# A change to a kernel

A Trainium2 kernel in Tile. Each change is traced through the code before it is run; then its result is given, and at the end why.

## The inputs

From the reference program:

~~~python
D_MODEL = 1024
BATCH = 1
SEQ = 256
DEPTH = 2
N_MIXERS = 2
N_HEADS = 16
HEAD_DIM = D_MODEL // N_HEADS
BLOCK_Q = 128
POOL_WINDOWS = (2, 4, 8, 16)
N_POOL_GROUPS = len(POOL_WINDOWS)
POOL_GROUP = D_MODEL // N_POOL_GROUPS
D_FF = 2816
PLE_DIM = 256
EPS = 1e-6
N_MIXERS_2 = 3
HEAD_DIM_2 = 64
N_HEADS_2 = D_MODEL // HEAD_DIM_2
D_FF_2 = 4 * D_MODEL
ROPE_THETA = 10000.0
NORM_EPS = 1e-6
NEG_INF = -1e30
NSA_KV_GROUPS = 4
NSA_CMP_LEN = 32
NSA_CMP_STRIDE = 16
NSA_CMP_HIDDEN = 4 * HEAD_DIM_2
NSA_SEL_LEN = 64
NSA_TOP_N = 16
NSA_WINDOW = 512
NSA_SEL_QBLOCK = 32
NSA_FORCE_BONUS = 1000.0
FOX_QBLOCK = 128
SWA_KV_HEADS = 2
SWA_WINDOW = 128
BAND_QBLOCK = 128
N_LAYERS_A = len(range(0, DEPTH, N_MIXERS_2))
N_LAYERS_B = len(range(1, DEPTH, N_MIXERS_2))
N_LAYERS_C = len(range(2, DEPTH, N_MIXERS_2))
_drawn_inputs = setup_inputs
def setup_inputs(seed=0):
    out = dict(first_inputs(seed))
    for name, value in second_inputs(seed + 1).items():
        if name != "x":
            out[name + "_2"] = value
    return out
def setup_inputs(seed=0):
    import zlib
    import numpy as np
    out = dict(_drawn_inputs(seed))
    spreads = {}
    factors = {'q_norm': 4.208, 'k_norm': 4.619, 'norm_ple': 5.321}
    for name, (base, spread) in spreads.items():
        noise = np.random.default_rng([zlib.crc32(name.encode()), seed]).standard_normal(out[name].shape)
        drawn = base * np.exp(spread * noise) if base else spread * noise
        out[name] = jnp.asarray(drawn.astype(out[name].dtype))
    for name, factor in factors.items():
        out[name] = (out[name] * factor).astype(out[name].dtype)
    return out
~~~

## The kernel

This version passes the check below. Parts that the changes do not touch are left out, as marked.

~~~python
# ... lines 1 to 4 stand in the diff
import concourse.tile as tile
from concourse import mybir
from concourse._compat import with_exitstack
F32 = mybir.dt.float32
F32R = mybir.dt.float32r
BF16 = mybir.dt.bfloat16
I32 = mybir.dt.int32
AF = mybir.ActivationFunctionType
ALU = mybir.AluOpType
AX = mybir.AxisListType
PSUM = bass.MemoryType.PSUM
P = 128
T = 256
D = 1024
# ... lines 19 to 24 left out
DH = 64
H = 16
# ... lines 27 to 29 left out
NCMP = 15
FILL = 36
FILL0 = 20
# ... lines 33 to 40 stand in the diff
    def __init__(self, ctx, tc, d):
        self.tc, self.nc, self.d = tc, tc.nc, d
        pool = lambda name, bufs, **k: ctx.enter_context(tc.tile_pool(name=name, bufs=bufs, **k))
        self.cp = pool("cp", 1)
# ... lines 45 to 49 left out
        self.np = pool("np", 2)
        self.sp = pool("sp", 4)
        self.ps = pool("ps", 1, space=PSUM)
# ... lines 53 to 57 left out
        self.acc, self.nsq = None, 0
        self.marks = [()]
        self.relief = None
# ... lines 61 to 67 stand in the diff
    def restream(self, stream, banks):
        self.streams[stream] = [0] + [f"b{i}" for i in banks]
# ... lines 70 to 74 left out
        return self.ps.tile([P, 512], F32, tag=self.turn(stream), name=stream)
    def slot(self, stream, shape, dt):
        return self.hp.tile(shape, dt, tag=self.turn(stream), name=stream)
    def tmp(self, shape, dt, name):
        return self.tp.tile(shape, dt, tag="t", name=name)
    def gain(self, g, k):
        return self.gains[:, g * KD + k : g * KD + k + 1]
    def const(self, c, n):
        return self.cst[:, c : c + n]
    def setup(self):
        nc, cp = self.nc, self.cp
        self.gains = cp.tile([P, NGAIN * KD], F32, name="gains")
        self.cst = cp.tile([P, NCONST], F32, name="cst")
# ... lines 88 to 94 stand in the diff
        self.load_table(LOGEXP)
# ... lines 96 to 102 stand in the diff
        xv = self.d["xT"].rearrange("p (k t) -> p k t", k=KD)
        raw = self.wr.tile([P, 2048], F32, tag="wr", name="raw0")
        for k in range(0, KD, 2):
            t = cp.tile([P, 2, T], F32, name=f"x{k}")
            nc.sync.dma_start(t, xv[:, k : k + 2])
            nc.sync.dma_start(raw[:, k * 256 : (k + 2) * 256], self.d["ffn1_gu"][0, 0, :, k * 256 : (k + 2) * 256])
            self.x += [t[:, 0], t[:, 1]]
        self.early = raw
    def setup_rest(self):
# ... lines 112 to 119 stand in the diff
        n = ap.shape[-1]
        raw = self.early
        if raw is None:
            raw = self.wr.tile([P, 2048], F32, tag="wr", name=f"{name}_r")
# ... lines 124 to 127 left out
        hi = self.wh.tile([P, 2048], F32R, tag="wh", name=f"{name}_h")
        lo = self.wl.tile([P, 2048], F32R, tag="wl", name=f"{name}_l")
        step = -(-n // parts)
        self.marks.append(self.marks[-1])
        with ExitStack() as st:
            for m in self.waits.pop(len(self.marks), ()) + (self.marks[-4] if len(self.marks) > 3 else ()):
# ... lines 134 to 141 left out
    def mark(self, *ins):
        self.marks[-1] = ins
    def act(self, out, src, func, **k):
        if self.table is None:
            return self.nc.scalar.activation(out, src, func, **k)
        with self.tc.issue_after(self.table.ins):
            self.last_act = self.nc.scalar.activation(out, src, func, **k)
# ... lines 149 to 154 stand in the diff
            with self.tc.issue_after(self.last_act.ins):
                self.table = nc.scalar.preload_act_table_set(name)
    def split(self, hi, lo, src):
        a = self.nc.scalar.activation(hi, src, AF.Copy)
        return a, self.nc.vector.tensor_tensor(lo, src, hi.bitcast(F32), ALU.subtract)
    def mm3(self, out, ah, al, bh, bl, start, stop):
        mm = self.nc.tensor.matmul
        mm(out, ah, bh, start=start, stop=False)
        mm(out, ah, bl, start=False, stop=False)
        mm(out, al, bh, start=False, stop=stop)
    def proj(self, out, w, ncol, m0, m=P):
        hi, lo = w
# ... lines 167 to 170 left out
        hi, lo = w
        ts = slice(t * P, (t + 1) * P)
        mm = self.nc.tensor.matmul
# ... lines 174 to 178 left out
    def rsqrt(self, y, v, t):
        nc = self.nc
        nc.vector.tensor_scalar(y.bitcast(I32), v.bitcast(I32), -0.5, float(0x5F3759DF), op0=ALU.mult, op1=ALU.add)
        self.newton(y, v, t, 3)
    def newton(self, y, v, t, n):
        nc = self.nc
        for _ in range(n):
            nc.vector.tensor_tensor(t, y, y, ALU.mult)
            nc.vector.scalar_tensor_tensor(t, t, -0.5, v, op0=ALU.mult, op1=ALU.mult)
            i = nc.vector.scalar_tensor_tensor(y, t, 1.5, y, op0=ALU.add, op1=ALU.mult)
        return i
    def warm(self, n):
        ps = self.bank("w")
        with ExitStack() as st:
            if self.last_mm is not None:
# ... lines 194 to 215 stand in the diff
            self.last_mm = nc.tensor.matmul(ps[:, :T], self.ones, a, start=i == 0, stop=i == len(self.acc) - 1)
# ... lines 217 to 235 stand in the diff
        for t in range(2):
# ... lines 237 to 250 stand in the diff
        self.mark(hi, lo())
        if g != G_FFN1:
            self.square_acc(self.x[k], self.nc.gpsimd)
# ... lines 254 to 263 left out
        hi, lo = t[:, 0], t[:, 1]
# ... lines 265 to 280 left out
    def ffn(self, gu, down, g_next, first=False):
        nc = self.nc
        self.assign(w=("b", range(8)), hid=("h", range(22)))
# ... lines 284 to 290 stand in the diff
            w = self.wload(gu[i], f"gu{i}", dmas=4 if first and i == 1 else 1)
            if i == 0 and first:
# ... lines 293 to 299 stand in the diff
            t = self.tmp([P, 2, T], F32, "gus")
            for j in range(2):
# ... lines 302 to 314 left out
    def add_x(self, m, ps, s, g_next):
        x = self.x[m]
        self.nc.vector.scalar_tensor_tensor(x, ps[:, :T], s, x, op0=ALU.mult, op1=ALU.add)
        self.done(m, g_next)
    def down(self, w, hid, ks, fin):
        for c in range(D // 256):
            ps = [self.bank("w") for _ in range(2)]
            k0 = 0
            for n in ks:
                hi, lo = self.wload(w[c, :, k0 * 256 : (k0 + n) * 256], "dn")
                for j in range(2):
                    for k in range(n):
                        s = slice(k * 256 + j * P, k * 256 + j * P + P)
                        h = hid[k0 + k]
                        self.mm3(
                            ps[j][:, :T], hi[:, s], lo[:, s], h[:, 0], h[:, 1], k0 + k == 0, k0 + k == len(hid) - 1
                        )
                k0 += n
# ... lines 333 to 346 stand in the diff
            for s in range(2):
                w = self.wload(wqkv[s * 4 + c], f"qk{s}")
                ps = self.bank("w")
                raw = self.slot("raw", [P, 2, 256], F32)
                for t in range(2):
                    self.proj_tok(ps[:, t * 256 : (t + 1) * 256], w, t)
                for t in range(2):
# ... lines 354 to 360 stand in the diff
                self.rsqrt(f[:, 2], f[:, 1], f[:, 3])
                n = self.slot("qkn", [P, 2, 256], F32)
                nc.vector.tensor_tensor(
                    n.rearrange("p t (h e) -> p (t h) e", e=DH),
# ... lines 365 to 368 left out
                pt = self.bank("a")
                for hh in range(2):
                    for t in range(2):
# ... lines 372 to 383 stand in the diff
            for t in range(2):
                self.proj_tok(ps[:, t * 256 : (t + 1) * 256], w, t)
# ... lines 386 to 409 stand in the diff
        a = self.slot("za", [P, 384], F32)
        self.act(a, zz, AF.Abs)
        self.act(a, a, AF.Exp, scale=-1.0)
        l = self.slot("zl", [P, 384], F32)
# ... lines 414 to 422 stand in the diff
        mm(po[r, 0:T], v[:, 0, hs], w[:, 0:256], start=True, stop=False)
        mm(po[r, P:T], v[:, 1, hs], w[:, 256:384], start=False, stop=True)
    def pool_mix(self, win, wgrp, g_next):
        nc = self.nc
        self.assign(
# ... lines 428 to 436 stand in the diff
                ps = self.bank("w")
                self.proj(ps[:, :T], w, 256, j * P)
                u = self.slot("u", [P, 16 + T], F32)
                nc.gpsimd.memset(u[:, :16], 0.0)
                nc.vector.tensor_tensor(u[:, 16:], ps[:, :T], r, ALU.mult)
                eng = nc.gpsimd if j else nc.vector
# ... lines 443 to 466 left out
    def ple(self, pT, wgate, wproj, g_next):
        nc = self.nc
        self.assign(w=("b", range(8)), pp=("h", (0, 1)))
        pr = self.tmp([P, 2, T], F32, "praw")
        nc.sync.dma_start(pr, pT.rearrange("p (k t) -> p k t", k=2))
# ... lines 472 to 478 stand in the diff
            w = self.wload(wgate[c], "pg")
            for j in range(2):
# ... lines 481 to 495 left out
    def post(self, w, hid, ks, g, g_next):
        with self.tc.tile_pool(name="mp", bufs=8) as mp:
            self.post_norm(mp, w, hid, ks, g, g_next)
    def post_norm(self, mp, w, hid, ks, g, g_next):
        nc = self.nc
        self.assign(w=("b", range(8)))
# ... lines 502 to 515 stand in the diff
                for i in range(len(tiles) + 1):
                    for k, done in ((tiles[i : i + 1], False), (tiles[max(i - 1, 0) : i], True)):
                        for k in k:
                            with ExitStack() as st:
                                if last is not None:
# ... lines 521 to 527 stand in the diff
            return
        self.warm(FILL)
# ... lines 530 to 532 left out
        hi, lo, last = {}, {}, None
        with ExitStack() as st:
            for i, k in steps:
                if last is not None:
# ... lines 537 to 543 stand in the diff
                    hi[k], lo[k] = self.norm_hi(k, g_next)
                else:
                    last = lo[k]()
                    st.close()
                    self.mark(hi[k], last)
                    self.square_acc(self.x[k], nc.gpsimd)
# ... lines 550 to 556 stand in the diff
            for j in range(2):
                ps = self.bank("w")
                self.proj(ps[:, :T], w, 256, j * P)
                t = self.tmp([P, 2, T], F32, "ups")
                nc.vector.scalar_tensor_tensor(t[:, 0], ps[:, :T], 0.0, r, op0=ALU.max, op1=ALU.mult)
                h = self.slot("hid2", [P, 2, T], F32R)
                nc.scalar.activation(t[:, 1], t[:, 0], AF.Square)
                self.mark(*self.split(h[:, 0], h[:, 1], t[:, 1]))
                hid.append(h)
        self.post(down, hid, (8, 8, 8, 8), g, g_next)
# ... lines 567 to 573 stand in the diff
        nc.gpsimd.tensor_tensor(t[:, 0], t[:, 0], self.rot[:, R_COS : R_COS + T], ALU.mult)
        nc.vector.tensor_tensor(dst, t[:, 0], t[:, 1], ALU.add)
    def compress(self, i, tok):
        nc = self.nc
        win = self.slot("win", [P, 2, 8, 4 * NCMP], F32)
        for gp in range(2):
            sw = self.bank("c")
# ... lines 581 to 583 left out
            for odd in range(2):
                for par in range(2):
                    src = tok[gp] if odd == par else sws
# ... lines 587 to 589 left out
                    for jh in range(2):
                        (nc.gpsimd if par else nc.vector).tensor_tensor(
                            win[pr, jh, :, g * NCMP : (g + 1) * NCMP],
                            sv[:, :, jh : jh + NCMP],
                            self.pos[pr, i, jh * 8 : (jh + 1) * 8, None].to_broadcast([DH, 8, NCMP]),
                            ALU.add,
                        )
# ... lines 597 to 616 stand in the diff
        y = hT[:, :, : 4 * NCMP]
        self.act(y, x, AF.Exp, scale=-1.0)
# ... lines 619 to 622 left out
    def nsa(self, g, g_next):
        with self.tc.tile_pool(name="nsa", bufs=1) as ap:
            o = self.nsa_heads(ap)
        self.post(self.d["nsa_out"], o, (8,), g, g_next)
# ... lines 627 to 664 stand in the diff
            for j in range(2):
                i = 2 * c + j
                gp, rr = divmod(i, 4)
                ps = self.bank("w")
# ... lines 669 to 675 stand in the diff
        tok = []
        for gp in range(2):
            ps = self.bank("w")
            self.proj(ps[:, :T], w, 256, gp * P)
# ... lines 680 to 684 left out
            tok.append(t)
        toks.append(tok)
    def nsa_keys(self, i, c0, r, kT):
        w = self.wload(self.d["nsa_kv"][i], "ks")
# ... lines 689 to 695 stand in the diff
        v = self.slot("vs", [P, 2, 256], F32)
        for t in range(2):
            self.proj_tok(ps[:, t * 256 : (t + 1) * 256], w, t)
        for t in range(2):
            self.nc.scalar.activation(v[:, t], ps[:, t * 256 : (t + 1) * 256], AF.Copy, scale=rc[:, t : t + 1])
        vv.append(v)
# ... lines 702 to 704 left out
        ps = self.bank("w")
# ... lines 706 to 710 left out
        pt = self.bank("w")
# ... lines 712 to 715 left out
    def compress_keys(self, tok, w2, kT):
        nc = self.nc
        hT = self.compress(0, tok)
        pk = self.bank("c")
        for par in range(2):
            for k in range(2):
                rhs = hT[:, k, : 4 * NCMP].rearrange("p (a b c) -> p a b c", a=2, b=2)[:, :, par]
                nc.tensor.matmul(
                    pk[DH * par : DH * (par + 1), 0 : 2 * NCMP].rearrange("p (a c) -> p a c", a=2),
# ... lines 725 to 731 stand in the diff
        pv = self.bank("c")
        for gg in range(4):
            for k in range(2):
                nc.tensor.matmul(
# ... lines 736 to 763 stand in the diff
            cm = sc[:, 0:288].rearrange("p (t c) -> p t c", t=2)[:, :, 0:16]
            red = nc.vector.tensor_reduce
            red(nmx[:, c : c + 2], cm, axis=AX.X, op=ALU.max, negate=True)
            red(nmx[:, c + 2 : c + 3], sc[:, 16:144], axis=AX.X, op=ALU.max, negate=True)
# ... lines 768 to 787 left out
        for e in range(2):
            h = 4 * (2 * gp + e) + rr
            fv = f[:, 6 * e : 6 * e + 6].rearrange("p (b t) -> p b t", b=3)
            nc.vector.tensor_tensor(fv, fv, gate[:, :, h].rearrange("p t b -> p b t"), ALU.mult)
# ... lines 792 to 809 stand in the diff
                eng.tensor_scalar(p[:, 0:128], p[:, 0:128], f[:, c : c + 1], None, op0=ALU.mult)
                eng.tensor_scalar(p[:, 128:384], p[:, 128:384], f[:, c + 1 : c + 2], None, op0=ALU.mult)
                self.pv(po[rs], p, v, gs, False, last, nc.vector if last else nc.scalar)
        oh = self.slot("on", [P, 2, T], F32R)
        self.split(oh[:, 0], oh[:, 1], po[:, :T])
        return oh
    def pv(self, po, p, v, cols, first, last, eng):
        nc = self.nc
        pt = self.bank("a")
# ... lines 819 to 828 left out
    def fox(self, g, g_next):
        with self.tc.tile_pool(name="fox", bufs=1) as ap:
            o = self.fox_heads(ap)
        self.post(self.d["fox_out"], o, (8,), g, g_next)
# ... lines 833 to 845 stand in the diff
        ps = self.bank("w")
# ... lines 847 to 849 left out
        one = ap.tile([16, T], F32, name="fone")
        cb = ap.tile([P, T], BF16, name="cb")
# ... lines 852 to 855 left out
        self.act(b, b, AF.Ln, bias=1.0)
        nc.vector.scalar_tensor_tensor(b, a, 0.0, b, op0=ALU.min, op1=ALU.subtract)
        nc.gpsimd.memset(one, 1.0)
        nc.vector.tensor_tensor_scan(a, one, b, 0.0, op0=ALU.mult, op1=ALU.add)
        nc.gpsimd.memset(cb, 0.0)
        cp = ap.tile([16, T], BF16, name="cpart")
# ... lines 862 to 866 left out
        sel = ap.tile([P, H], BF16, name="sel")
        nc.vector.tensor_copy(sel, self.const(C_SEL, H))
        nsel = ap.tile([P, H], BF16, name="nsel")
        nc.vector.tensor_scalar(nsel, self.const(C_SEL, H), -1.0, None, op0=ALU.mult)
        o = []
        for c in range(4):
# ... lines 873 to 885 left out
            v = self.slot("fv", [P, 2, 256], F32)
            for t in range(2):
                self.proj_tok(ps[:, t * 256 : (t + 1) * 256], w, t)
            for t in range(2):
# ... lines 890 to 916 stand in the diff
        st = self.sp.tile([P, 6], F32, tag="fst", name="fst")
        p = self.slot("fp", [P, 384], F32)
        for t, sl in ((0, slice(0, 128)), (1, slice(128, 384))):
            nc.vector.tensor_reduce(st[:, t : t + 1], s[:, sl], axis=AX.X, op=ALU.max, negate=True)
            self.act(p[:, sl], s[:, sl], AF.Exp, bias=st[:, t : t + 1], accum_out=st[:, 2 + t : 3 + t])
        nc.vector.reciprocal(st[:, 4:6], st[:, 2:4])
        for t, sl in ((0, slice(0, 128)), (1, slice(128, 384))):
            eng = nc.vector if end else nc.gpsimd
            eng.tensor_scalar(p[:, sl], p[:, sl], st[:, 4 + t : 5 + t], None, op0=ALU.mult)
        hc = h % 4
        self.pv(po[rs], p, v, slice(hc * DH, (hc + 1) * DH), True, True, nc.vector if e else nc.scalar)
# ... lines 928 to 957 left out
def _consts():
# ... lines 959 to 963 left out
    end = np.arange(16)[None, :] * 16 + 31
    for t, o in ((0, C_MC), (1, C_CM1)):
        c[:, o : o + 16] = np.where((end <= i + t * P) & (end < 16 * NCMP + 31), 0, NEG)
    c[:, C_MC + 16 : C_MC + 144] = np.where(j > i, NEG, 0)
    c[:, C_MS : C_MS + P] = np.where(i >= j, NEG, 0)
    for g, w in enumerate(WINS):
        c[:, C_CNT + 16 * g : C_CNT + 16 * (g + 1)] = f(1) / np.minimum(np.arange(16) + 1, w).astype(f)
# ... lines 971 to 976 stand in the diff
    i, j = np.arange(P)[:, None], np.arange(P)[None, :]
    c = np.zeros((P, NROPE), f)
    for m in range(P):
        if m % DH < DH // 2:
# ... lines 981 to 1044 left out
~~~

## The check

Each version is built for the chip and then run in the instruction-level simulator with its race detector on. The run must end, and the outputs must be finite and agree with the reference within bounds. A version can fail by a data race, a semaphore race, a deadlock, NaN or inf, wrong values, a read of memory that it has not written, or a refusal by the build. The simulator fills memory that was never written with NaN and refuses most reads of bytes that still belong to an earlier tile. Tile gives a tile its slot at its first write; tiles of one tag take their slots in the order in which the code first writes them, while other ready work may be reordered; a deadlock over slots is found when the kernel is built.

## Change 1, to the kernel above

~~~diff
--- before.py
+++ after.py
@@ -1,4 +1,3 @@
-import math
 from contextlib import ExitStack, contextmanager
 import numpy as np
 import concourse.bass as bass
@@ -33,8 +32,8 @@
 LOGEXP = "natural_log_exp_and_others"
 G_FFN1, G_MIX, G_FFN2, G_PLE, G_2, G_POOL = 0, 2, 4, 6, 8, 16
 NGAIN = 17
-C_ID, C_NT, C_MC, C_MS, C_CM1, C_CNT, C_SEL, C_VM = 0, 128, 256, 400, 528, 544, 608, 624
-NCONST = 625
+C_ID, C_NT, C_MC, C_MS, C_CM1, C_CNT, C_SEL, C_VM, C_II = 0, 128, 256, 400, 528, 544, 608, 624, 625
+NCONST = 685
 R_ROT, R_SWAP, R_COS, R_SIN = 0, 128, 256, 512
 NROPE = 768
 class Net:
@@ -61,7 +60,7 @@
         self.waits = {}
         self.last_mm = None
         self.last_hi = None
-        self.table = None
+        self.table, self.loaded = None, None
         self.last_act = None
     def assign(self, **streams):
         self.streams = {k: [0] + [f"{v[0]}{i}" for i in v[1]] for k, v in streams.items()}
@@ -88,7 +87,8 @@
         self.qkg = cp.tile([P, 2], F32, name="qkg")
         self.ident = self.const(C_ID, P)
         self.ones = cp.tile([P, P], F32, name="ones")
-        self.negones = cp.tile([P, P], F32, name="negones")
+        self.nt = cp.tile([P, P], F32R, name="nt")
+        self.negones = cp.tile([P, P], F32R, name="negones")
         self.eps = cp.tile([P, 1], F32, name="eps")
         self.identb = cp.tile([P, P], BF16, name="identb")
         self.maskb = cp.tile([P, 288], BF16, name="maskb")
@@ -96,7 +96,6 @@
         self.fill = cp.tile([P, T], BF16, name="fill")
         nc.gpsimd.memset(self.fill, 1.0)
         nc.gpsimd.memset(self.ones, 1.0)
-        nc.gpsimd.memset(self.negones, -1.0)
         nc.gpsimd.memset(self.eps, EPS)
         nc.scalar.dma_start(self.gains, self.d["gains"])
         self.x = []
@@ -112,8 +111,11 @@
         nc = self.nc
         nc.sync.dma_start(self.cst, self.d["consts"])
         nc.sync.dma_start(self.qkg, self.d["qk_gain"])
-        self.nc.vector.tensor_copy(self.identb, self.ident)
-        self.nc.vector.tensor_copy(self.maskb, self.const(C_MC, 288))
+        nc.vector.tensor_copy(self.identb, self.ident)
+        nc.vector.tensor_copy(self.maskb, self.const(C_MC, 288))
+        nc.vector.tensor_scalar(self.qkg[:, :1], self.qkg[:, :1], DH**-0.5, None, op0=ALU.mult)
+        nc.scalar.activation(self.nt, self.const(C_NT, P), AF.Copy)
+        nc.scalar.activation(self.negones, self.ones, AF.Copy, scale=-1.0)
     def wload(self, ap, name, parts=4, dmas=1):
         nc = self.nc
         eng = nc.gpsimd if self.relief == len(self.marks) else nc.vector
@@ -149,6 +151,9 @@
         return self.last_act
     def load_table(self, name):
         nc = self.nc
+        if name == self.loaded:
+            return
+        self.loaded = name
         if self.last_act is None:
             self.table = nc.scalar.preload_act_table_set(name)
         else:
@@ -194,22 +199,28 @@
                 st.enter_context(self.tc.issue_after(self.last_mm.ins))
             for _ in range(n):
                 self.nc.tensor.matmul(ps[:, :T], self.fill[:, :P], self.fill, start=True, stop=True)
-    def square_acc(self, src, eng, rows=1, tail=0):
+    def square_acc(self, src, eng, rows=1, tail=0, own=False):
         nc = self.nc
         i = self.nsq % KD
         if i == 0:
             self.acc = []
         self.nsq += 1
         apart = i < rows or i >= KD - tail
-        sq = self.np.tile([P, T], F32, tag="acc" if i < rows else "sq", name="sq", bufs=2 if i < rows else 3)
-        self.last_sq = nc.scalar.activation(sq, src, AF.Square)
+        if i >= rows and tail:
+            sq = self.tmp([P, T], F32, "sq")
+        else:
+            sq = self.np.tile([P, T], F32, tag="acc" if i < rows else "sq", name="sq", bufs=2 if i < rows else 3)
+        if own:
+            self.last_sq = eng.tensor_tensor(sq, src, src, ALU.mult)
+        else:
+            self.last_sq = nc.scalar.activation(sq, src, AF.Square)
         if apart:
             self.acc.append(sq)
         else:
             acc = self.acc[i % rows]
             eng.tensor_tensor(acc, acc, sq, ALU.add)
         return self.last_sq
-    def rstd_bc(self, fast=False, hold=None):
+    def rstd_bc(self, hold=None):
         nc = self.nc
         ps = self.bank("n" if "n" in self.streams else "w")
         for i, a in enumerate(self.acc):
@@ -217,19 +228,15 @@
         v = self.np.tile([P, T], F32, tag="nv", name="nv", bufs=1)
         t = self.np.tile([P, T], F32, tag="nt", name="nt", bufs=1)
         r = self.np.tile([P, T], F32, tag="nr", name="nr")
-        if fast:
-            self.act(t, ps[:, :T], AF.Ln, scale=1.0 / D, bias=self.eps)
-            e = self.act(r, t, AF.Exp, scale=-0.5)
+        self.act(t, ps[:, :T], AF.Ln, scale=1.0 / D, bias=self.eps)
+        e = self.act(r, t, AF.Exp, scale=-0.5)
         nc.vector.tensor_scalar(v, ps[:, :T], 1.0 / D, EPS, op0=ALU.mult, op1=ALU.add)
-        if fast:
-            i = self.newton(r, v, t, 1)
-            if hold is not None:
-                for k in range(3):
-                    self.waits[len(self.marks) + hold + k] = (e, i)
-        else:
-            self.rsqrt(r, v, t)
+        i = self.newton(r, v, t, 1)
+        if hold is not None:
+            for k in range(3):
+                self.waits[len(self.marks) + hold + k] = (e, i)
         return r
-    def rstd_col(self, fast=False):
+    def rstd_col(self):
         nc = self.nc
         ps = self.bank("n" if "n" in self.streams else "w")
         (a,) = self.acc
@@ -237,14 +244,10 @@
             nc.tensor.matmul(ps[:, t : t + 1], a[:, t * P : (t + 1) * P], self.ones[:, :1], start=True, stop=True)
         s = self.sp.tile([P, 6], F32, tag="rc", name="rc")
         v, t, r = s[:, 0:2], s[:, 2:4], s[:, 4:6]
-        if fast:
-            self.act(t, ps[:, 0:2], AF.Ln, scale=1.0 / D, bias=self.eps)
-            self.act(r, t, AF.Exp, scale=-0.5)
+        self.act(t, ps[:, 0:2], AF.Ln, scale=1.0 / D, bias=self.eps)
+        self.act(r, t, AF.Exp, scale=-0.5)
         nc.vector.tensor_scalar(v, ps[:, 0:2], 1.0 / D, EPS, op0=ALU.mult, op1=ALU.add)
-        if fast:
-            self.newton(r, v, t, 1)
-        else:
-            self.rsqrt(r, v, t)
+        self.newton(r, v, t, 1)
         return r
     def norm_in(self, k, g):
         hi, lo = self.norm_hi(k, g)
@@ -284,7 +287,7 @@
         if first:
             self.warm(FILL0)
         else:
-            r = self.rstd_bc(True)
+            r = self.rstd_bc()
             self.load_table("silu_and_others")
         hid = []
         for i in range(KF):
@@ -293,7 +296,7 @@
                 with self.tc.issue_after(self.last_hi.ins):
                     for k in range(KD):
                         self.square_acc(self.x[k], nc.vector if k % 2 else nc.gpsimd, 2)
-                r = self.rstd_bc(True)
+                r = self.rstd_bc()
                 self.load_table("silu_and_others")
             if i == 3 and first:
                 self.setup_rest()
@@ -333,14 +336,20 @@
             for j in range(2):
                 fin(c * 2 + j, ps[j])
     def stick(self, wqkv, wo, g_next):
+        with self.tc.tile_pool(name="stick", bufs=1) as ap:
+            o = self.stick_heads(ap, wqkv)
+        self.down(wo, o, (8,), lambda m, ps: self.add_x(m, ps, 1.0, g_next))
+    def stick_heads(self, ap, wqkv):
         nc = self.nc
         self.assign(
             w=("b", range(6)), z=("b", (3, 4, 5)), a=("b", (6,)), o=("b", (7,)), n=("b", (6, 7)),
-            raw=("h", (0, 1)), sqh=("h", (2, 3)), qkn=("h", (4, 5)), qkTs=("h", (6, 7, 8, 9)), v=("h", (10, 11)),
-            za=("h", (12, 13)), zl=("h", (14, 15)), zs=("h", (16, 17)), zw=("h", (18, 19)), os=("h", range(20, 28)),
+            raw=("h", (0, 1)), sqh=("h", (2, 3)), qkn=("h", (4, 5)), qkTs=("h", (6, 7, 8, 9, 32, 33)),
+            v=("h", (10, 11)),
+            za=("h", (12, 13)), zl=("h", (14, 15)), zs=("h", (16, 17)), zw=("h", (18, 19)),
+            zp=("h", (28, 29, 30, 31)), os=("h", range(20, 28)),
         )
         self.load_table(LOGEXP)
-        rc = self.rstd_col(True)
+        rc = self.rstd_col()
         o = []
         for c in range(4):
             qk = []
@@ -354,7 +363,7 @@
                     nc.scalar.activation(raw[:, t], ps[:, t * 256 : (t + 1) * 256], AF.Copy, scale=rc[:, t : t + 1])
                 sq = self.slot("sqh", [P, 8, DH], F32)
                 rawh = raw.rearrange("p t (h e) -> p (t h) e", e=DH)
-                nc.scalar.activation(sq, rawh, AF.Square)
+                nc.gpsimd.tensor_tensor(sq, rawh, rawh, ALU.mult)
                 f = self.sp.tile([P, 4, 8], F32, tag="f", name="f")
                 nc.vector.tensor_reduce(f[:, 0], sq, axis=AX.X, op=ALU.add)
                 nc.vector.tensor_scalar(f[:, 1], f[:, 0], 1.0 / DH, EPS, op0=ALU.mult, op1=ALU.add)
@@ -372,12 +381,19 @@
                         nc.tensor.transpose(
                             pt[:, hh * T + t * P : hh * T + (t + 1) * P], n[:, t, hh * P : (hh + 1) * P], self.ident
                         )
-                tt = self.slot("qkTs", [P, 2, T], F32)
-                nc.vector.tensor_scalar(
-                    tt.rearrange("p a t -> p (a t)"), pt, self.qkg[:, s : s + 1], None if s else DH**-0.5,
-                    op0=ALU.mult, **({} if s else {"op1": ALU.mult}),
-                )
-                qk.append(tt)
+                parts = [self.slot("qkTs", [P, 2, T], F32R) for _ in range(2)]
+                parts += [ap.tile([P, 2, T], F32R, tag="ql", name="ql", bufs=2)] if s == 0 else []
+                for e in range(2):
+                    rs, other = slice(DH * e, DH * (e + 1)), slice(DH * (1 - e), DH * (2 - e))
+                    src, g = pt[rs].rearrange("p (a t) -> p a t", a=2), self.qkg[rs, s : s + 1]
+                    nc.scalar.activation(parts[e][rs], src, AF.Copy, scale=g)
+                    if s == 0:
+                        nc.gpsimd.tensor_copy(parts[e][other], parts[e][rs])
+                    nc.vector.scalar_tensor_tensor(
+                        parts[e][other] if s else parts[2][rs], src, g, parts[e][rs].bitcast(F32),
+                        op0=ALU.mult, op1=ALU.subtract,
+                    )
+                qk.append(parts)
             w = self.wload(wqkv[8 + c], "v")
             ps = self.bank("w")
             v = self.slot("v", [P, 2, 256], F32)
@@ -386,24 +402,27 @@
             for t in range(2):
                 nc.scalar.activation(v[:, t], ps[:, t * 256 : (t + 1) * 256], AF.Copy, scale=rc[:, t : t + 1])
             self.restream("w", (0, 1, 2))
+            if c == 3:
+                self.restream("z", (4, 5, 6, 3))
             for hh in range(2):
                 po = self.bank("o")
                 for e in range(2):
-                    self.stick_head(po, qk[0][:, hh], qk[1][:, hh], v, 2 * hh + e, e)
+                    self.stick_head(po, qk[0][e][:, hh], qk[0][2][:, hh], qk[1][e][:, hh], v, 2 * hh + e, e)
                 oh = self.slot("os", [P, 2, T], F32R)
                 self.split(oh[:, 0], oh[:, 1], po[:, :T])
                 o.append(oh)
-        self.down(wo, o, (8,), lambda m, ps: self.add_x(m, ps, 1.0, g_next))
-    def stick_head(self, po, qT, kT, v, hc, e):
+        return o
+    def stick_head(self, po, qh, ql, ks, v, hc, e):
         nc = self.nc
         mm = nc.tensor.matmul
         r = slice(DH * e, DH * (e + 1))
         ms = self.maskb[:, 144:272]
-        nt = self.const(C_NT, P)
         z = self.bank("z")
         z0, z1 = z[:, 0:256], z[:, 256:384]
-        mm(z0, kT[r, 0:P], qT[r, :], start=True, stop=False)
-        mm(z1, kT[r, P:T], qT[r, P:T], start=False, stop=False)
+        mm(z0, ks[:, 0:P], qh, start=True, stop=False)
+        mm(z0, ks[r, 0:P], ql[r], start=False, stop=False)
+        mm(z1, ks[:, P:T], qh[:, P:T], start=False, stop=False)
+        mm(z1, ks[r, P:T], ql[r, P:T], start=False, stop=False)
         mm(z[:, 0:P], self.identb, ms, start=False, stop=False)
         mm(z1, self.identb, ms, start=False, stop=True)
         zz = z[:, 0:384]
@@ -414,9 +433,12 @@
         self.act(l, a, AF.Ln, bias=1.0)
         sp = self.slot("zs", [P, 384], F32)
         nc.vector.scalar_tensor_tensor(sp, zz, 0.0, l, op0=ALU.max, op1=ALU.add)
-        mm(z0, nt, sp[:, 0:256], start=False, stop=False, skip_group_check=True)
-        mm(z[:, P:T], self.negones, sp[:, 256:384], start=False, stop=False, skip_group_check=True)
-        mm(z1, nt, sp[:, 256:384], start=False, stop=True, skip_group_check=True)
+        parts = [self.slot("zp", [P, 384], F32R) for _ in range(2)]
+        self.split(parts[0], parts[1], sp)
+        for p in parts:
+            mm(zz, self.nt, p, start=False, stop=False, skip_group_check=True)
+        for p in parts:
+            mm(z[:, P:T], self.negones, p[:, 256:384], start=False, stop=p is parts[1], skip_group_check=True)
         w = self.slot("zw", [P, 384], F32)
         self.act(w, zz, AF.Exp)
         hs = slice(hc * DH, (hc + 1) * DH)
@@ -428,9 +450,11 @@
             w=("b", range(8)), u=("h", (0, 1, 2, 13)), pd=("h", (7, 8)), pool=("h", range(9, 13)),
             s0=("h", (3, 4)), s1=("h", (5, 6)),
         )
-        r = self.rstd_bc(True)
+        r = self.rstd_bc()
         wg = self.wload(wgrp, "grp")
         for g in reversed(range(4)):
+            if g == 0:
+                self.relief = len(self.marks)
             w = self.wload(win[g], "pin")
             pl = []
             for j in range(2):
@@ -472,7 +496,7 @@
         pp = [self.slot("pp", [P, 2, T], F32R) for _ in range(2)]
         for k in range(2):
             self.split(pp[k][:, 0], pp[k][:, 1], pr[:, k])
-        r = self.rstd_bc(True)
+        r = self.rstd_bc()
         self.load_table("sigmoid_and_others")
         wp = self.wload(wproj, "wp")
         for c in range(4):
@@ -502,14 +526,19 @@
         m = []
         def fin(i, ps):
             t = mp.tile([P, T], F32, tag="m", name="m")
-            a = self.square_acc(ps[:, :T], nc.vector, tail=2)
-            self.mark(nc.scalar.activation(t, ps[:, :T], AF.Copy, scale=self.gain(g, i)))
+            if i < 4:
+                self.mark(nc.scalar.activation(t, ps[:, :T], AF.Copy))
+                self.square_acc(t, nc.gpsimd, tail=2, own=True)
+            else:
+                a = self.square_acc(ps[:, :T], nc.vector, tail=2)
+                self.mark(nc.scalar.activation(t, ps[:, :T], AF.Copy))
             if i == KD - 1:
+                self.acc.insert(2 if len(ks) == 1 else 1, self.acc.pop(0))
                 self.marks[-2] = (a,)
                 self.relief = len(self.marks) + 1
             m.append(t)
         self.down(w, hid, ks, fin)
-        r = self.rstd_bc(True)
+        r = self.rstd_bc()
         if g_next is None:
             for eng, tiles in ((nc.vector, (0, 1, 2, 4, 5, 7)), (nc.gpsimd, (3, 6))):
                 last = None
@@ -521,7 +550,12 @@
                                     st.enter_context(self.tc.issue_after(last.ins))
                                 if done:
                                     last = eng.tensor_tensor(self.x[k], self.x[k], m[k], ALU.add)
+                                elif eng is nc.vector:
+                                    last = eng.scalar_tensor_tensor(
+                                        m[k], m[k], self.gain(g, k), r, op0=ALU.mult, op1=ALU.mult
+                                    )
                                 else:
+                                    eng.tensor_scalar(m[k], m[k], self.gain(g, k), None, op0=ALU.mult)
                                     last = eng.tensor_tensor(m[k], m[k], r, ALU.mult)
                             if done:
                                 self.done(k, None)
@@ -537,7 +571,9 @@
                     st.close()
                     st.enter_context(self.tc.issue_after(last.ins))
                 if i == 0:
-                    last = nc.vector.tensor_tensor(m[k], m[k], r, ALU.mult)
+                    last = nc.vector.scalar_tensor_tensor(
+                        m[k], m[k], self.gain(g, k), r, op0=ALU.mult, op1=ALU.mult
+                    )
                 elif i == 1:
                     last = nc.vector.tensor_tensor(self.x[k], self.x[k], m[k], ALU.add)
                     st.close()
@@ -550,7 +586,7 @@
     def mlp(self, up, down, g, g_next):
         nc = self.nc
         self.assign(w=("b", range(8)), hid2=("h", range(32)))
-        r = self.rstd_bc(True)
+        r = self.rstd_bc()
         hid = []
         for c in range(KF2 // 2):
             w = self.wload(up[c], "up")
@@ -567,7 +603,7 @@
     def rope(self, dst, ps, r, scale):
         nc = self.nc
         t = self.tmp([P, 2, T], F32, "rope")
-        nc.vector.scalar_tensor_tensor(t[:, 0], ps, scale, r, op0=ALU.mult, op1=ALU.mult)
+        self.mark(nc.vector.scalar_tensor_tensor(t[:, 0], ps, scale, r, op0=ALU.mult, op1=ALU.mult))
         sw = self.bank("rot")
         nc.tensor.matmul(sw[:, :T], self.rot[:, R_ROT : R_ROT + P], t[:, 0], start=True, stop=True)
         nc.vector.tensor_tensor(t[:, 1], sw[:, :T], self.rot[:, R_SIN : R_SIN + T], ALU.mult)
@@ -597,20 +633,23 @@
         ph = self.bank("c")
         for jh in range(2):
             w = self.wload(self.d["cmp_w1"][i, :, jh * 2048 : (jh + 1) * 2048], "cw1")
-            wi = [self.slot("winp", [P, 8, 4 * NCMP], F32R) for _ in range(2)]
-            self.split(wi[0], wi[1], win[:, jh])
             for j in range(8):
+                if j % 4 == 0:
+                    wi = self.slot("winp", [P, 4, 2, 4 * NCMP], F32R)
+                    self.split(wi[:, :, 0], wi[:, :, 1], win[:, jh, j : j + 4])
                 s = slice(j * 256, (j + 1) * 256)
-                o, st, en = ph[: 4 * NCMP, :256], jh == 0 and j == 0, jh == 1 and j == 7
-                nc.tensor.matmul(o, wi[0][:, j], w[0][:, s], start=st, stop=False)
-                nc.tensor.matmul(o, wi[0][:, j], w[1][:, s], start=False, stop=False)
-                nc.tensor.matmul(o, wi[1][:, j], w[0][:, s], start=False, stop=en)
-        h = self.tmp([P, 256], F32, "cmpa")[: 4 * NCMP]
-        nc.scalar.activation(h, ph[: 4 * NCMP, :256], AF.Copy)
+                st, en = jh == 0 and j == 0, jh == 1 and j == 7
+                both = wi[:, j % 4].rearrange("p i c -> p (i c)")
+                pair = [(8 * NCMP, both, w[0]), (4 * NCMP, wi[:, j % 4, 0], w[1])]
+                for q, (n, lhs, rhs) in enumerate(reversed(pair) if en else pair):
+                    nc.tensor.matmul(ph[:n, :256], lhs, rhs[:, s], start=st and q == 0, stop=en and q == 1)
+        h = self.tmp([P, 256], F32, "cmpa")[: 8 * NCMP]
+        nc.scalar.activation(h, ph[: 8 * NCMP, :256], AF.Copy)
         pt = self.bank("c")
         for k in range(2):
-            nc.tensor.transpose(
-                pt[:, k * 64 : k * 64 + 4 * NCMP], h[:, k * P : (k + 1) * P], self.ident[: 4 * NCMP, : 4 * NCMP]
+            nc.tensor.matmul(
+                pt[:, k * 64 : k * 64 + 4 * NCMP], h[:, k * P : (k + 1) * P], self.const(C_II, 4 * NCMP)[: 8 * NCMP],
+                start=True, stop=True,
             )
         hT = self.np.tile([P, 2, 64], F32, tag="hT", name="hT")
         x = pt[:, :128].rearrange("p (k c) -> p k c", k=2)[:, :, : 4 * NCMP]
@@ -627,38 +666,42 @@
     def nsa_heads(self, ap):
         nc, d = self.nc, self.d
         self.assign(
-            w=("b", (0, 1, 3, 4)), rot=("b", (2,)), z=("b", (3, 4, 5)), a=("b", (6,)), o=("b", (7,)), c=("b", (5, 6)), n=("b", (6, 7)),
-            win=("h", (0, 1)), winp=("h", (2, 3, 4, 5)), tok=("h", range(8, 12)), vs=("h", (6, 7)), on=("h", range(8, 16)), qT=("h", (16, 17)),
+            w=("b", (0, 1, 3, 4)), rot=("b", (2,)), z=("b", (3, 4, 5)), a=("b", (6,)), o=("b", (7,)),
+            c=("b", (5, 6)), n=("b", (6, 7)),
+            win=("h", (0, 1)), winp=("h", (2, 3, 4, 5)), tok=("h", range(8, 12)), keys=("h", range(12, 16)),
+            vs=("h", (6, 7)), on=("h", range(8, 16)), qT=("h", (16, 17)), qs=("h", (4, 5)),
             pw=("h", (18, 19, 0)), pc=("h", (20, 21, 1)), cT=("h", (22,)), pTs=("h", (23, 2, 3)),
         )
         mm = nc.tensor.matmul
         self.load_table(LOGEXP)
-        r = self.rstd_bc(True, 4)
-        rc = self.rstd_col(True)
+        r = self.rstd_bc(4)
+        rc = self.rstd_col()
         self.rot = ap.tile([P, NROPE], F32, name="rot")
         nc.sync.dma_start(self.rot, d["rope"])
         self.pos = ap.tile([P, 2, 16], F32, name="pos")
         nc.sync.dma_start(self.pos, d["cmp_pos"].rearrange("p (i j) -> p i j", i=2))
         w2 = ap.tile([P, 2, 2, DH], F32, name="w2")
         nc.sync.dma_start(w2, d["cmp_w2"].rearrange("p (i k e) -> p i k e", i=2, k=2))
-        kT = [ap.tile([P, 528], F32, name=f"kT{gp}") for gp in range(2)]
-        vc = ap.tile([16, 4, DH], F32, name="vc")
-        for gp in range(2):
-            nc.gpsimd.memset(kT[gp][:, 271:272], 0.0)
+        kT = [self.cp.tile([P, 528], F32R, tag=f"xp{i}", name=f"kT{i}") for i in range(6)]
+        vc = ap.tile([P, 4, DH], F32, name="vc")
+        tcms = [ap.tile([P, 2, 2, 32], F32, name=f"tcm{i}") for i in range(2)]
+        for t in tcms:
+            nc.gpsimd.memset(t, 0.0)
         gate = ap.tile([P, 2, H, 3], F32, name="gateT")
         vv, toks = [], []
         self.nsa_tok(0, r, toks)
         self.nsa_tok(1, r, toks)
+        self.nsa_vals(4, rc, vv)
+        self.compress_keys(toks[0], w2, kT)
         self.nsa_keys(2, 272, r, kT)
-        self.compress_keys(toks[0], w2, kT)
         self.nsa_keys(3, 0, r, kT)
-        self.nsa_vals(4, rc, vv)
         self.compress_vals(toks[1], w2, vc)
         self.nsa_vals(5, rc, vv)
         self.nsa_gate(r, gate)
         self.restream("w", (0, 1))
         self.streams["rot"] = self.streams["w"]
-        self.restream("z", (2, 3, 4, 5))
+        self.restream("z", (2, 3, 4))
+        self.restream("a", (5, 6))
         o = []
         for c in range(4):
             w = self.wload(d["nsa_q"][c], "q")
@@ -669,7 +712,12 @@
                 self.proj(ps[:, :T], w, 256, j * P)
                 qT = self.slot("qT", [P, T], F32)
                 self.rope(qT, ps[:, :T], r, DH**-0.5)
-                o.append(self.nsa_pair(gp, rr, qT, kT[gp], vv, vc, gate, i == 7))
+                qs = self.slot("qs", [P, 2, T], F32R)
+                for e in range(2):
+                    rs, other = slice(DH * e, DH * (e + 1)), slice(DH * (1 - e), DH * (2 - e))
+                    nc.scalar.activation(qs[rs, e], qT[rs], AF.Copy)
+                    nc.vector.tensor_tensor(qs[other, e], qT[rs], qs[rs, e].bitcast(F32), ALU.subtract)
+                o.append(self.nsa_pair(gp, rr, qs, kT, vv, vc, tcms[i % 2], gate, i == 7))
         return o
     def nsa_tok(self, i, r, toks):
         w = self.wload(self.d["nsa_kv"][i], "kc")
@@ -689,7 +737,18 @@
         for gp in range(2):
             ps = self.bank("w")
             self.proj(ps[:, :T], w, 256, gp * P)
-            self.rope(kT[gp][:, c0 : c0 + T], ps[:, :T], r, 1.0)
+            t = self.slot("keys", [P, T], F32)
+            self.rope(t, ps[:, :T], r, 1.0)
+            self.put_keys(kT, gp, c0, T, t)
+    def put_keys(self, kT, gp, c0, n, src):
+        nc = self.nc
+        c = slice(c0, c0 + n)
+        for e in range(2):
+            rs, other = slice(DH * e, DH * (e + 1)), slice(DH * (1 - e), DH * (2 - e))
+            hi = kT[2 * gp + e]
+            nc.scalar.activation(hi[rs, c], src[rs], AF.Copy)
+            nc.vector.tensor_tensor(kT[4 + gp][rs, c], src[rs], hi[rs, c].bitcast(F32), ALU.subtract)
+            nc.gpsimd.tensor_copy(hi[other, c], hi[rs, c])
     def nsa_vals(self, i, rc, vv):
         w = self.wload(self.d["nsa_kv"][i], "vs")
         ps = self.bank("w")
@@ -725,7 +784,10 @@
                     w2[:, 0, k], rhs, start=k == 0, stop=k == 1,
                 )
         for gp in range(2):
-            nc.vector.tensor_copy(kT[gp][:, 256 : 256 + NCMP], pk[:, gp * NCMP : (gp + 1) * NCMP])
+            t = self.sp.tile([P, 16], F32, tag="kc", name="kc")
+            nc.gpsimd.memset(t[:, NCMP:], 0.0)
+            nc.vector.tensor_copy(t[:, :NCMP], pk[:, gp * NCMP : (gp + 1) * NCMP])
+            self.put_keys(kT, gp, 256, 16, t)
     def compress_vals(self, tok, w2, vc):
         nc = self.nc
         hT = self.compress(1, tok)
@@ -736,28 +798,33 @@
                     pv[:NCMP, gg * DH : (gg + 1) * DH], hT[:, k, gg * NCMP : (gg + 1) * NCMP], w2[:, 1, k],
                     start=k == 0, stop=k == 1,
                 )
-        nc.vector.tensor_copy(vc[:NCMP].rearrange("p g e -> p (g e)"), pv[:NCMP, : 4 * DH])
-    def nsa_pair(self, gp, rr, qT, kT, vv, vc, gate, end):
+        for i in range(4):
+            nc.scalar.activation(vc[32 * i : 32 * i + NCMP].rearrange("p g e -> p (g e)"),
+            pv[:NCMP, : 4 * DH], AF.Copy)
+    def nsa_pair(self, gp, rr, qs, kT, vv, vc, pad, gate, end):
         nc = self.nc
         mm = nc.tensor.matmul
         mc = self.maskb[:, 16:144]
         po = self.bank("o")
         st = self.sp.tile([P, 4, 12], F32, tag="st", name="st")
         nmx, sm, f = st[:, 0], st[:, 1], st[:, 2]
-        tcm = self.np.tile([P, 2, 2, 16], F32, tag="tcm", name="tcm")
+        tcm = pad[:, :, :, :16]
         pw, pc = [], []
         for e in range(2):
-            q = qT[DH * e : DH * (e + 1)]
-            k = kT[DH * e : DH * (e + 1)]
+            rs = slice(DH * e, DH * (e + 1))
             sw = self.bank("z")
             sc = self.bank("z")
-            mm(sw[:, 0:128], q[:, 0:P], k[:, 0:128], start=True, stop=False)
+            def score(out, t, c0, c1):
+                ts = slice(t * P, (t + 1) * P)
+                mm(out, qs[:, e, ts], kT[2 * gp + e][:, c0:c1], start=True, stop=False)
+                mm(out, qs[rs, e, ts], kT[4 + gp][rs, c0:c1], start=False, stop=False)
+            score(sw[:, 0:128], 0, 0, 128)
             mm(sw[:, 0:128], self.identb, mc, start=False, stop=True)
-            mm(sw[:, 128:384], q[:, P:T], k[:, 0:256], start=True, stop=False)
+            score(sw[:, 128:384], 1, 0, 256)
             mm(sw[:, 256:384], self.identb, mc, start=False, stop=True)
-            mm(sc[:, 0:144], q[:, 0:P], k[:, 256:400], start=True, stop=False)
+            score(sc[:, 0:144], 0, 256, 400)
             mm(sc[:, 0:144], self.identb, self.maskb[:, 0:144], start=False, stop=True)
-            mm(sc[:, 144:416], q[:, P:T], k[:, 256:528], start=True, stop=False)
+            score(sc[:, 144:416], 1, 256, 528)
             mm(sc[:, 144:160], self.identb, self.maskb[:, 272:288], start=False, stop=False)
             mm(sc[:, 288:416], self.identb, mc, start=False, stop=True)
             c = 6 * e
@@ -792,18 +859,18 @@
         fc = f.rearrange("p (e c) -> p e c", e=2)[:, :, 0:2]
         nc.vector.tensor_tensor(tcm, tcm, fc[:, :, :, None].to_broadcast([P, 2, 2, 16]), ALU.mult)
         if end:
-            self.restream("a", (6, 2, 3))
+            self.restream("a", (5, 6, 2))
         ptc = self.bank("a")
-        for e in range(2):
-            for t in range(2):
-                nc.tensor.transpose(ptc[:16, (2 * e + t) * P : (2 * e + t + 1) * P], tcm[:, e, t], self.ident)
-        cT = self.slot("cT", [P, 512], F32)
-        nc.scalar.activation(cT[:16], ptc[:16], AF.Copy)
+        nc.tensor.transpose(ptc[:, :P], pad.rearrange("p e t c -> p (e t c)"), self.ident)
+        cT = self.slot("cT", [P, P], F32)
+        nc.scalar.activation(cT, ptc[:, :P], AF.Copy)
         for e in range(2):
             g = 2 * gp + e
             rs = slice(DH * e, DH * (e + 1))
             gs = slice(DH * g, DH * (g + 1))
-            mm(po[rs, 0:T], vc[:NCMP, g], cT[:NCMP, e * T : (e + 1) * T], start=True, stop=False)
+            for t in range(2):
+                cs = slice(32 * (2 * e + t), 32 * (2 * e + t) + NCMP)
+                mm(po[rs, t * P : (t + 1) * P], vc[cs, g], cT[cs], start=t == 0, stop=False)
             for p, n, v, last in ((pc[e], 2, vv[0], False), (pw[e], 4, vv[1], True)):
                 c = 6 * e + n
                 eng = nc.vector if end and e else nc.gpsimd
@@ -833,13 +900,13 @@
     def fox_heads(self, ap):
         nc, d = self.nc, self.d
         self.assign(
-            w=("b", range(6)), z=("b", (3, 4, 5)), a=("b", (6,)), o=("b", (7,)), n=("b", (6, 7)),
+            w=("b", range(6)), z=("b", (3, 4)), a=("b", (5, 6)), o=("b", (7,)), n=("b", (6, 7)),
             fqk=("h", range(6)), fv=("h", (6, 7, 8)), fp=("h", range(9, 13)), pTs=("h", range(13, 17)),
-            fon=("h", range(17, 25)),
+            fon=("h", range(17, 25)), fsk=("h", (25, 26, 27, 28)), fkl=("h", (29, 30, 31)),
         )
         self.load_table(LOGEXP)
-        r = self.rstd_bc(True)
-        rc = self.rstd_col(True)
+        r = self.rstd_bc()
+        rc = self.rstd_col()
         bf = ap.tile([16, 1], F32, name="bf")
         nc.sync.dma_start(bf, d["fox_b"])
         w = self.wload(d["fox_f"], "fl")
@@ -890,27 +957,34 @@
                 nc.scalar.activation(v[:, t], ps[:, t * 256 : (t + 1) * 256], AF.Copy, scale=rc[:, t : t + 1])
             self.restream("w", (0, 1, 2))
             for j in range(2):
+                qs = [self.slot("fsk", [P, 2, T], F32R) for _ in range(2)]
+                kl = self.slot("fkl", [P, T], F32R)
+                for e in range(2):
+                    rs, other = slice(DH * e, DH * (e + 1)), slice(DH * (1 - e), DH * (2 - e))
+                    for i, lo in ((0, qs[e][other, 0]), (1, kl[rs])):
+                        src, hi = qk[i][rs, j], qs[e][rs, i]
+                        nc.scalar.activation(hi, src, AF.Copy)
+                        nc.vector.tensor_tensor(lo, src, hi.bitcast(F32), ALU.subtract)
+                    nc.scalar.activation(qs[e][other, 1], qk[1][rs, j], AF.Copy)
                 po = self.bank("o")
                 for e in range(2):
                     h = 4 * c + 2 * j + e
-                    if h == H - 2:
-                        self.restream("a", (6, 2))
-                    self.fox_head(po, qk[0][:, j], qk[1][:, j], v, h, e, cb, sel, nsel, h == H - 1)
+                    self.fox_head(po, qs[e], kl, v, h, e, cb, sel, nsel, h == H - 1)
                 oh = self.slot("fon", [P, 2, T], F32R)
                 self.split(oh[:, 0], oh[:, 1], po[:, :T])
                 o.append(oh)
         return o
-    def fox_head(self, po, qT, kT, v, h, e, cb, sel, nsel, end):
+    def fox_head(self, po, qk, kl, v, h, e, cb, sel, nsel, end):
         nc = self.nc
         mm = nc.tensor.matmul
         rs = slice(DH * e, DH * (e + 1))
-        q, k = qT[rs], kT[rs]
         mc = self.maskb[:, 16:144]
         s = self.bank("z")
         for o, t, n in ((0, 0, 128), (128, 1, 256)):
             out = s[:, o : o + n]
             ts = slice(t * P, (t + 1) * P)
-            mm(out, q[:, ts], k[:, 0:n], start=True, stop=False)
+            mm(out, qk[:, 0, ts], qk[:, 1, 0:n], start=True, stop=False)
+            mm(out, qk[rs, 0, ts], kl[rs, 0:n], start=False, stop=False)
             mm(out, nsel[:80, h : h + 1].to_broadcast([80, P]), cb[:80, 0:n], start=False, stop=False)
             mm(out, cb[:80, ts], sel[:80, h : h + 1].to_broadcast([80, n]), start=False, stop=False)
             mm(out[:, n - P : n], self.identb, mc, start=False, stop=True)
@@ -971,6 +1045,7 @@
     for k in range(3):
         c[32 * k : 32 * k + 16, C_SEL : C_SEL + 16] = np.eye(16)
     c[:, C_VM] = np.arange(P) >= 31
+    c[: 8 * NCMP, C_II : C_II + 4 * NCMP] = np.tile(np.eye(4 * NCMP), (2, 1))
     return c
 def _rope():
     f = np.float32
~~~

### Trace

1. The hunks, in order.
- `import math` goes; `C_II` adds 60 constant columns (NCONST 685); `self.loaded` skips repeated table loads.
- `nt` and `negones` become F32R, written in `setup_rest`; `qkg[:, :1]` is scaled in place.
- `square_acc`: `tmp` tiles when `tail` is set, and an `own` square.
- `rstd_bc`, `rstd_col`: only the Ln/Exp path stays.
- `stick`: new pool with tag `ql`, hi/lo q and k, stream `zp`, z banks (4, 5, 6, 3) at c=3.
- `pool_mix`: `relief`. `post_norm`: the gain moves after the norm; `acc` is reordered. `rope`: a mark.
- `compress`: hi and lo stacked on 120 partitions, folded with `C_II`.
- `nsa_heads`: six F32R `kT` on tags `xp0..5`; `vc` on 128 partitions; padded `tcms`; `qs`; `put_keys`.
- `compress_keys`, `compress_vals`: tile `kc`, four copies of `vc`.
- `nsa_pair`: `score`, one transpose, four compressed-value matmuls into `po`.
- `fox`: split q and k, streams `fsk` and `fkl`, banks regrouped.

2. Setup. No printed line uses `math`; the left-out lines cannot be checked. `nt` is copied from `cst` after its DMA in `setup_rest`, called at `i == 3 and first`, ahead of `stick`. `negones` reads `ones`, memset in `setup`. `qkg` is scaled once after its DMA, and the scale in `stick` is removed. Every printed `rstd_*` call passed `True`, so the path is unchanged; `rstd_bc(4)` still sets `hold`.

3. `square_acc` with tail=2, rows=1. At i=0 the square goes to tag `acc`, at i=1..5 it is added to `acc[0]`, at i=6, 7 it is kept apart. For i<4 `t` is now the unscaled copy, so squaring it gives the same sum. GpSimd reads SBUF `t`, never PSUM. The gain returns as `m*gain*r` in all three consumers. At i=7, `a` comes from the else branch. The reorder of `acc` only permutes three summands. Two `tmp` tiles stay live until the matmul; the depth of pool `tp` is left out.

4. `stick_heads` operands. For s=0: `parts[e][rs]` is q hi, `parts[e][other]` a copy of it, `parts[2][rs]` q lo. For s=1: `parts[e][rs]` is k hi, `parts[e][other]` k lo. Then `mm(z0, ks[:, 0:P], qh)` over 128 partitions gives kh·qh + kl·qh, and `ks[r]` with `ql[r]` gives kh·ql. Every partition read is written in the `e` loop. `qkTs` takes four of six slots per c: h6–h9, then h32, h33, h6, h7. The reuse waits on the heads of c=0, which need nothing from c=1. The depth of `hp` is left out.

5. Are the operand rules met? The `scalar_tensor_tensor` has `src` in PSUM, with `g` and `parts[e][rs]` both starting at 64·e; only the output moves, to partition 0 or 64. The GpSimd copies shift 64 partitions in SBUF; the Trainium skill does not say that is refused. Its page GPSIMD Engine Reference warns that consecutive Pool instructions are no barrier between cores. Here each copy's source is written by ScalarE, a cross-engine dependency.

6. `stick_head` bank z. The first matmul has `start=True` on 128 output partitions; z1's first write finds clear bits and overwrites. The later `nt` matmuls cover 0:384, all written, and accumulate. The K=64 matmul shares rows of the array with the full-height one before it, and the full-height `identb` matmul follows. At c=3, b6 also serves `a`, whose `pt` is consumed before any head starts.

7. `compress`. `wi` is [P, 4, 2, 60], 1920 bytes a partition. `both` has 120 columns: rows 0–59 get hi·w0, rows 60–119 lo·w0; the second matmul adds hi·w1 to rows 0–59. At jh=0, j=0 the 120-row matmul carries `start`. At jh=1, j=7 the order reverses, so the 120-row one carries `stop`. The fold is `h[:120, 128 cols].T @ [I; I]`, a [128, 60] sum of both halves. `C_II` spans 625..684, matching 685.

8. `kT` coverage. Columns 0:256 come from `nsa_keys(3, 0)`, 256:272 from `compress_keys` (column 271 zero through the `kc` memset), 272:528 from `nsa_keys(2, 272)`. Hi fills both halves of `kT[0..3]`; lo fills `kT[4+gp][rs]` for both e. All of 0:528 is written before `score`. The earlier users of tags `xp0..5` are left out, so neither the space nor the slot hand-over can be formed. `keys` h12–h15 are free before `on` reaches them. `score` gives qh·kh + ql·kh, then qh·kl, with the `start` pattern of the old line.

9. `pad` is zeroed once; columns 16:32 stay zero. After the transpose, row 32·(2e+t)+c of `cT` holds compressed position c. `vc` has rows 0–14, 32–46, 64–78 and 96–110 written, exactly the rows `cs` reads. Values and coverage close.

10. The four matmuls `mm(po[rs, t * P : (t + 1) * P], vc[cs, g], cT[cs], start=t == 0, stop=False)`:
- e=0, t=0: operands at partition 0, output partitions 0–63, columns 0:128.
- e=0, t=1: operands at 32, output partitions 0–63, columns 128:256.
- e=1, t=0: operands at 64, output 64–127, columns 0:128.
- e=1, t=1: operands at 96, output 64–127, columns 128:256.

The written-bits hold: t=0 clears its two quadrants of b7, t=1 overwrites, `pv` with `first=False` accumulates.

11. Do t=0 and t=1 collide? Each has K=15. The Trainium skill, page TensorE: Matmul & The Clock Gate, states that the operands' start partition sets the row tile and that matmuls in distinct row groups run concurrently. So these are row tiles 0 and 32 of equal size, issued back to back. Both write `po`, one tile on bank b7, in quadrants 0 and 1. Its page PSUM — Partial Sum Buffer states that different row tiles must not access one bank together, that software must order them, and that disjoint columns do not help. Tile gives two TensorE instructions queue order only. No printed instruction or wait stands between them; both become ready on the one copy into `cT`. The old code issued one matmul at partition 0 per e. The conflict first arises at c=0, j=0, e=0, and repeats at rows 64 and 96.

12. Could the build stop first? Starts 0, 32, 64 and 96 are all legal tile positions, and `vc[cs]` and `cT[cs]` start alike, so no printed rule refuses it. The ScalarE writes to `vc` start at 0, 32, 64, 96.

13. `fox`. `qs[e][:, 0]` is q hi and lo, `qs[e][:, 1]` k hi twice, `kl[rs]` k lo; all are written before the heads. K=128, K=64 and K=80 follow each other, and for e=1 rows 64–127 and 0–79 overlap. No pair of disjoint row tiles meets.

14. Weighing. Values, coverage and printed slot use close everywhere. Space, F32R handling and the `xp` tags rest on left-out lines and give no finding. The one fault in the printed lines is the unordered pair of row-tile writes into b7 in `nsa_pair`, present in every pair. The forecast is a PSUM bank conflict reported as a data race, with the doubt that the scheduler may place other TensorE work between the two or that the detector may not count them.

Verdict before the run: it fails with a data race (chance of passing: 42 in 100).

### Result

The version failed with a data race.

~~~text
PsumBankConflict: PSUM bank conflict (core 0): PE WRITE(o_13383) and the earlier PE WRITE(o_13383) both use PSUM bank 3, partitions 0-31, and nothing orders them: the earlier instruction is PE instruction #8664 and engine PE is only synchronized with PE instructions through #8656. PSUM collision: two Tensor Engine matmuls from different row tiles (stationary operands at SBUF partitions 0 and 32, tiling mode 32x64) write the same PSUM bank quadrant (partitions 0-63 and 0-63) without ordering. The PE array runs different row tiles of one tiling mode concurrently; on trn2 this is NRT error 1004 (PSUM_COLLISION) at 4 or more fp32 columns per matmul and silently wrong sums at 1-2 columns.
Prior Instruction I-13449 :  PE Matmult wait:S[Activation_49]>=1277 out=[dt.float32@o_13383_set:[[512, 64], [1, 128]]] in=[dt.float32@cT_13447_set:[[128, 15], [1, 128]], dt.float32@vc_12585_set:[[256, 15], [1, 64]]] start_tensor_calc=True stop_tensor_calc=False tile_size=(32, 64) tile_position=(0, 0) 
Current Instruction I-13450 :  PE Matmult out=[dt.float32@o_13383_set+128:[[512, 64], [1, 128]]] in=[dt.float32@cT_13447_set+4096:[[128, 15], [1, 128]], dt.float32@vc_12585_set+8192:[[256, 15], [1, 64]]] start_tensor_calc=False stop_tensor_calc=False tile_size=(32, 64) tile_position=(32, 0) 
~~~

## Trying a fix

Step 11 of the trace found this fault. Both named writes, #8664 (`cT` row 0) and the current one (byte offset 4096, row 32), are t=0 and t=1 of e=0. A repair must give both one row tile; moving the blocks during evacuation does that and keeps the single transpose.

~~~diff
--- before.py
+++ after.py
@@ -799,7 +799,5 @@
                     start=k == 0, stop=k == 1,
                 )
-        for i in range(4):
-            nc.scalar.activation(vc[32 * i : 32 * i + NCMP].rearrange("p g e -> p (g e)"),
-            pv[:NCMP, : 4 * DH], AF.Copy)
+        nc.scalar.activation(vc[:NCMP].rearrange("p g e -> p (g e)"), pv[:NCMP, : 4 * DH], AF.Copy)
     def nsa_pair(self, gp, rr, qs, kT, vv, vc, pad, gate, end):
         nc = self.nc
@@ -863,13 +861,12 @@
         ptc = self.bank("a")
         nc.tensor.transpose(ptc[:, :P], pad.rearrange("p e t c -> p (e t c)"), self.ident)
-        cT = self.slot("cT", [P, P], F32)
-        nc.scalar.activation(cT, ptc[:, :P], AF.Copy)
+        cT = self.slot("cT", [P, 512], F32)
+        for i in range(4):
+            nc.scalar.activation(cT[:16, i * P : (i + 1) * P], ptc[32 * i : 32 * i + 16, :P], AF.Copy)
         for e in range(2):
             g = 2 * gp + e
             rs = slice(DH * e, DH * (e + 1))
             gs = slice(DH * g, DH * (g + 1))
-            for t in range(2):
-                cs = slice(32 * (2 * e + t), 32 * (2 * e + t) + NCMP)
-                mm(po[rs, t * P : (t + 1) * P], vc[cs, g], cT[cs], start=t == 0, stop=False)
+            mm(po[rs, 0:T], vc[:NCMP, g], cT[:NCMP, e * T : (e + 1) * T], start=True, stop=False)
             for p, n, v, last in ((pc[e], 2, vv[0], False), (pw[e], 4, vv[1], True)):
                 c = 6 * e + n
~~~

Block i = 2e+t lands on partitions 0 to 15 at columns 128i, so one K=15 matmul per e reads 256 written columns and always uses row tile 0. `vc` needs only its first 15 rows. The `cT` tile grows to 2048 bytes, the size the version before the change used. The copies start at PSUM partitions 0, 32, 64 and 96, all legal. The main doubt is a later fault, in `fox` or in the values, that the stop in the first pairs hid. Chance of passing: 77 in 100.

The patched version passed the check.

The run confirms that no race remains with one row tile; it was not run on a chip. The patch cures the fault. It gives up the four copies of `vc` and the single copy into `cT`, and keeps the one transpose. "byte offset 4096" is false: 4096 = 32·128 counts elements. "must give both one row tile" is too strong: an ordering or separate PSUM tiles would also do. The smaller `vc` write was not tested alone.

## Why change 1 failed

The rule that decides is on the Trainium skill's page PSUM — Partial Sum Buffer: TensorE writes from different row tiles of one tiling mode into one bank × quadrant collide unless software orders them, at disjoint columns too. Before the change, one matmul per e, always with operands at partition 0, kept these lines on a single row tile.

A chip would be harmed: that page measured error 1004 from 4 fp32 columns up, and these matmuls write 128.

The trace in hindsight. Steps 10 and 11 decided it. `b7` is a pool tag; the message places the bank as 3 and does not name the trip, so c=0, j=0 is only likely.

Step 6 goes too far at "consumed before any head starts": the e=0 head needs only `pt[0:64]` of s=1, so the reads of `pt[64:128]` may still be pending. That is harmless, since the next tile on tag b6 waits for them.

Steps 2, 3, 4 and 8 rested on left-out lines (`math`, `tp`, `hp`, `xp` tags). The build accepted them, and the patched version passed with them in the simulator. Both doubts of step 14 are settled: no other TensorE work ordered the pair, and the detector counts it.

To carry over. When a change stacks small-K matmul operands at partitions 0, 32, 64 and 96, list each matmul's row tile beside its output bank and quadrants. Two different row tiles of one tiling mode that write the same bank × quadrant collide unless something orders them, even at disjoint columns; an ordering, one row tile for both or separate PSUM tiles cures the pair.
